# Two-layer transformer trunk with mixed attention, modulation and routed experts

A Trainium2 kernel in raw Bass, and a series of changes to it. Each change is traced through the code, then its result is given.

Python builds one list, `STEPS`, and every engine's program except the sync queue's walks it through `walk()`, which also hands out running counts of the `mmb` banks, the `trb` transposes and the gather slots. The sync queue loads weight tiles into the three-slot ring `wt`, while the GPSIMD queue first fills `mod_slot` views of `expert` with modulation weights and later gathers expert rows into the same buffer. The tensor engine multiplies into the two `mmb` banks, transposes into `trb`, and sums early modulation tiles and expert outputs in `acc`. The scalar engine copies PSUM out and raises `mm_free` and `t_free`, and the vector engine does norms, routing and dot products. Counting semaphores such as `mm_full`, `t_full`, `mod_full` and `w_in_slot` order the engines, and `weave` spreads the gathers over other steps by their assumed cost.

## The inputs

The reference program's inputs, by name, type and shape:

~~~text
x_prompt: float32 [1, 128, 1024]
x_sample: float32 [1, 256, 1024]
c: float32 [1, 1024]
cache_diff_k: float32 [1, 2, 128, 4, 2, 32]
cache_diff_v: float32 [1, 2, 128, 4, 64]
cache_mla_ckv: float32 [1, 2, 128, 128]
cache_mla_krope: float32 [1, 2, 128, 32]
cache_gqa_k: float32 [1, 2, 128, 2, 64]
cache_gqa_v: float32 [1, 2, 128, 2, 64]
c_ctx: float32 [1024]
w_mod: float32 [2, 1024, 6144]
b_mod: float32 [2, 6144]
w_in: float32 [2, 1024, 1952]
diff_lambda: float32 [2, 4, 32]
diff_subln_g: float32 [2, 64]
mla_q_norm_g: float32 [2, 256]
mla_kv_norm_g: float32 [2, 128]
mla_w_uq: float32 [2, 256, 384]
mla_w_ukv: float32 [2, 128, 512]
gqa_q_norm_g: float32 [2, 64]
gqa_k_norm_g: float32 [2, 64]
w_out: float32 [2, 1024, 1024]
ln1_g: float32 [2, 1024]
ln1_b: float32 [2, 1024]
ln2_g: float32 [2, 1024]
ln2_b: float32 [2, 1024]
peer_wq: float32 [2, 1024, 2048]
peer_keys: float32 [2, 8, 2, 128, 128]
peer_u: float32 [2, 16384, 1024]
peer_v: float32 [2, 16384, 1024]
~~~

## The kernel

This version passes the check below. Parts that the changes do not touch are left out, as marked.

~~~python
import itertools
import math
from contextlib import ExitStack
import concourse.bass as bass
from concourse import mybir
F32 = mybir.dt.float32
I32 = mybir.dt.int32
U32 = mybir.dt.uint32
ALU = mybir.AluOpType
ACT = mybir.ActivationFunctionType
X = mybir.AxisListType.X
P = 128
D = 1024
KT = D // P
L = 2
PAST = 128
GRID_W = 64
EPS = 1e-6
ALPHA = (2 * L) ** 0.25
N_EXP = 128 * 128
TOPK = 16
R_HEADS = 8
SLOTS = R_HEADS * TOPK
AQ, AK, AV, CQ, CKV, KR, GQ, GK, GV, WIN = 0, 256, 512, 768, 1024, 1152, 1184, 1696, 1824, 1952
CA_K, CA_V, CA_CKV, CA_KR, CA_GK, CA_GV, CA_N = 0, 256, 512, 640, 672, 800, 928
G_Q, G_K, G_SUB, G_KV, G_CQ, G_N = 0, 64, 128, 192, 320, 576
WT = 2048 + 256
IN_T = 8
IN_C = WIN // IN_T
OUT_T = 4
WQ_T = 8
MOD_T = 4
UQ_N = 384
UKV_N = 512
MATS = 20
SCALE = [32 ** -0.5] * 8 + [96 ** -0.5] * 4 + [64 ** -0.5] * 8
RING = 15
WRING = 3
HALF = SLOTS // 2
STRIP = 512
GELU_C = (2 / math.pi) ** 0.5
RROWS = 2
BLOCKS = {"P": (0,), "S": (1, 2)}
KEYS = {"P": 1, "S": 3}
KV = 3840
AREA = KV + 3968
def lambda_init(l):
    return 0.8 - 0.6 * math.exp(-0.3 * l)
COST = {"mod": 2.8, "madd": 1.3, "cols": 1.5, "ln1": 5.5, "h_t": 2.5, "win": 6.8, "prep": (1.2, 7, 2.6, 3), "k_t": 2, "q_t": 4, "q_rope": 1.5,
        "qm_t": 1, "cache_t": 2, "kv_mla": 5, "heads": 2, "mix": 1, "wout": 3.6, "ln_x": (2.5, 5.2, 2.5),
        "ln_h": 5.2, "route": 1.5, "topk": 4.7, "pick": (4.4, 6.5, 4.4, 6.5), "fin": (1.3, 6.5, 2.5), "idx_t": 1}
def cost_of(x):
    if x[:3] == ("win", 0, "S"):
        return 2.5
    c = COST[x[0]]
    return c[x[4]] if type(c) is tuple else c
PREP_PIECES = {"P": 2, "S": 4}
HEAD_TURNS = 3
WIN_ORDER = (3, 4, 5, 6, 7, 0, 1, 2)
def ln1_steps(l, s, b):
    return [("ln1", l, s, b, 0), ("h_t", l, s, b, 0)]
def win_steps(l, s):
    out = []
    for n in WIN_ORDER:
        out.append(("win", l, s, n, 0))
        if n == 4:
            out += [("prep", l, s, b, 0) for b in BLOCKS[s]]
        if n == 7:
            out += [("prep", l, s, b, i) for b in BLOCKS[s] for i in range(1, max(PREP_PIECES[s] - 1, 2))]
    if s == "S":
        out += [("prep", l, s, b, 3) for b in BLOCKS[s]]
    return out
def key_steps(l, s):
    out = [("k_t", l, s, b, 0) for b in BLOCKS[s]]
    if s == "S":
        out += [("cache_t", l, s, 0, 0)]
    return out + [("kv_mla", l, s, 0, 0)]
def block_steps(l, s, b):
    out = [("q_t", l, s, b, 0), ("q_rope", l, s, b, 0), ("qm_t", l, s, b, 0)]
    out += [("heads", l, s, b, i) for i in range(MATS + HEAD_TURNS)]
    out += [("mix", l, s, b, 0), ("h_t", l, s, b, 1)]
    out += [("wout", l, s, b, n) for n in range(OUT_T)]
    out += [("ln_x", l, s, b, i) for i in range(3)] + [("ln_h", l, s, b, 0), ("h_t", l, s, b, 2)]
    for n in range(WQ_T + 1):
        out += [("route", l, s, b, n)]
        if n >= 2:
            out += [("topk", l, s, b, n - 2)]
        if n - 2 == R_HEADS // 2 - 1:
            out += [("pick", l, s, b, i) for i in (0, 1)]
    return out + [("topk", l, s, b, R_HEADS - 1)] + [("pick", l, s, b, i) for i in (2, 3)] + [("idx_t", l, s, b, 0)]
def mod_steps(l, rows_=range(6)):
    return [("mod", l, "", row, c) for row in rows_ for c in range(MOD_T)]
def fill(steps, fillers, after):
    out, todo, due = [], list(fillers), 0
    for x in steps:
        out.append(x)
        due += after.get(x[0], 0)
        out += todo[:int(due)]
        todo, due = todo[int(due):], due % 1
    return out + todo
def between(steps, others):
    out, n = [], 0
    for i, x in enumerate(steps):
        out.append(x)
        to = len(others) * (i + 1) // len(steps)
        out, n = out + others[n:to], to
    return out
LEAD = HALF + 8
BLEND = "u" * LEAD + ("vvvv" + "uuuu") * ((SLOTS - LEAD) // 4) + "v" * (SLOTS - (SLOTS - LEAD))
H_BACK = 96
def weave(l, b, side):
    out = []
    cost, done = sum(cost_of(x) for x in side), 0
    count = {"u": 0, "v": 0}
    def gathers_to(n):
        while sum(count.values()) < n:
            at = sum(count.values())
            kind = BLEND[at]
            k = count[kind]
            run = len(BLEND[at:n]) - len(BLEND[at:n].lstrip(kind))
            if kind == "v":
                run = -(-run // 4) * 4
                if k == HALF:
                    out.append(("wdiag", l, "", b, 1))
            run = min(run, k // HALF * HALF + HALF - k)
            out.append((kind, l, "", b, (k, run)))
            count[kind] += run
            if kind == "u" and count[kind] % HALF == 0:
                out.append(("gelu", l, "", b, count[kind] // HALF - 1))
    gathers_to(4)
    for x in side:
        out.append(x)
        done += cost_of(x)
        gathers_to(4 + int((2 * SLOTS - 4) * done / cost))
    gathers_to(2 * SLOTS)
    return out
def fins(l, b):
    return [("fin", l, "", b, i) for i in range(3)]
def early_mod(x):
    return x[0] == "mod" and (x[1] == 0 or x[3] < 4)
def plan():
    p, s1, s2 = ln1_steps(0, "P", 0), ln1_steps(0, "S", 1), ln1_steps(0, "S", 2)
    win = win_steps(0, "P")
    first = mod_steps(0, (1, 0))
    steps = [("cond", 0, "", 0, 0)] + first[:2] + p[:1] + first[2:] + [("madd", 0, "", 0, 0), ("cols", 0, "", 0, 0)] + p[1:]
    steps += win[:1] + s1[:1] + win[1:5] + s1[1:] + s2[:1] + win[5:9] + s2[1:] + win[9:]
    prompt = key_steps(0, "P") + block_steps(0, "P", 0)
    mix, norm = prompt.index(("mix", 0, "P", 0, 0)), prompt.index(("ln_h", 0, "P", 0, 0))
    cut = prompt.index(("pick", 0, "P", 0, 1)) + 1
    project = prompt.index(("wout", 0, "P", 0, OUT_T - 1)) + 1
    rest = mod_steps(0, (5,)) + mod_steps(1, range(4))
    steps += fill(prompt[:mix], mod_steps(0, (2,)) + [("madd", 0, "", 0, 1)] + mod_steps(0, (3, 4)) + rest[:2],
                  {"k_t": 1, "kv_mla": 1, "q_t": 1, "qm_t": 2, "heads": 0.45})
    steps += prompt[mix:project] + [("madd", 0, "", 0, 2), ("cols", 0, "", 0, 1)] + fill(prompt[project:norm], rest[2:7], {"ln_x": 2})
    steps += fill(prompt[norm:cut], rest[7:] + [("madd", 0, "", 0, 3), ("cols", 1, "", 0, 0)], {"route": 1, "pick": 4})
    sample = win_steps(0, "S")
    early = [x for x in sample if x[0] == "win"]
    steps += weave(0, 0, between(prompt[cut:], early) + [x for x in sample if x[0] != "win"] + key_steps(0, "S")
                   + block_steps(0, "S", 1))
    steps += weave(0, 1, fins(0, 0) + block_steps(0, "S", 2) + mod_steps(1, (4, 5)) + [("cols", 1, "", 0, 1)])
    steps += weave(0, 2, fins(0, 1) + ln1_steps(1, "P", 0) + win_steps(1, "P") + key_steps(1, "P") + block_steps(1, "P", 0))
    steps += weave(1, 0, fins(0, 2) + ln1_steps(1, "S", 1) + ln1_steps(1, "S", 2) + win_steps(1, "S") + key_steps(1, "S")
                   + block_steps(1, "S", 1))
    steps += weave(1, 1, fins(1, 0) + block_steps(1, "S", 2))
    steps += weave(1, 2, fins(1, 1)) + fins(1, 2)
    return with_h(steps)
def with_h(steps):
    for i in range(3 * L):
        l, b = divmod(i, 3)
        at = next(j for j, x in enumerate(steps) if x[0] == "h_t" and x[1] == l and x[3:] == (b, 2))
        if i > 0:
            was = divmod(i - 1, 3)
            at = max(at, next(j for j, x in enumerate(steps) if x[0] == "v" and (x[1], x[3]) == was and x[4][0] >= H_BACK))
        assert at < steps.index(("u", l, "", b, (0, 4)))
        steps = steps[:at + 1] + [("h_b", l, "", b, 0)] + steps[at + 1:]
    return steps
def rows_wanted(x):
    kind, l, s, b, e = x
    st = {"P": 0, "S": 1}.get(s, int(b > 0))
    return tuple(16 * l + (2 * r + st if r < 6 else 6 + r) for r in
                 {("ln_x", 0): (2,), ("ln_x", 2): (6, 7), ("fin", 0): (5,), ("fin", 2): (8, 9)}.get((kind, e), ()))
def with_rows(steps):
    def after(i, x):
        kind, l, s, b, e = x
        if kind == "fin":
            return i - 2 if e == 0 else steps.index((kind, l, s, b, 0))
        return steps.index({0: ("wout", l, s, b, OUT_T - 2), 2: ("ln_x", l, s, b, 0)}[e])
# ... lines 188 to 198 left out
STEPS = with_rows(plan())
MODS = [x for x in STEPS if x[0] == "mod"]
EARLY = sum(early_mod(x) for x in MODS)
SUMS = sum(x[0] == "madd" for x in STEPS)
MOD_RING = RING // 2
assert all(early_mod(x) for x in MODS[:EARLY])
def route_banks(e, mm):
    return (mm + 1, mm) if e == 1 else (mm, mm + (e < WQ_T))
def banks_used(x):
    kind, l, s, i, e = x
    if early_mod(x):
        return 0, 0
    if kind == "heads":
        return int(e < MATS), int(2 <= e < MATS + 2)
    if kind == "route":
        return (e < WQ_T) + (e > 0), 0
    return {"idx_t": (0, 1), "gelu": (0, 1), "cond": (0, 1), "mod": (1, 0), "cols": (1, 0), "row": (2, 0), "h_t": (0, 2), "win": (1, 0), "k_t": (0, 2), "q_t": (1, 2), "qm_t": (0, 1),
            "cache_t": (0, 2), "kv_mla": (4 + KEYS.get(s, 0), 0), "wout": (1, 0)}.get(kind, (0, 0))
def walk():
    mm = t = slot = 0
    for x in STEPS:
        yield x, mm, t, slot
        a, b = banks_used(x)
        mm, t = mm + a, t + b
        if x[0] in "uv":
            slot += x[4][1]
GATHERS = [(x[0], (3 * x[1] + x[3]) * SLOTS + x[4][0] + i) for x in STEPS if x[0] in "uv" for i in range(x[4][1])]
def pair(i):
    return i // HALF * HALF + i % 4 * 16 + i % HALF // 4
# ... lines 228 to 254 left out
def trunk_program(nc, t_in, t_out):
    with ExitStack() as ctx:
        def sb(name, shape, dt=F32):
            return ctx.enter_context(nc.sbuf_tensor(name, shape, dt))
        def ps(name, shape):
            return ctx.enter_context(nc.psum_tensor(name, shape, F32))
        def sem(name):
            return ctx.enter_context(nc.semaphore(name))
# ... lines 263 to 302 left out
        def cut(t, at, shape):
            n = int(math.prod(shape))
            v = t[:, at:at + n]
            if len(shape) == 2:
                v = v.rearrange("p (a b) -> p a b", b=shape[1])
            if len(shape) == 3:
                v = v.rearrange("p (a b c) -> p a b c", b=shape[1], c=shape[2])
            return v
        def proj(b):
            j = max(b - 1, 0)
            return wide[:, j * WIN:(j + 1) * WIN]
        def part(l, b):
            return (3 * l + b) % 2
        def views(first, last, *shapes):
            out, at = [], first
            for shape in shapes:
                out.append(cut(area, at, shape))
                at += int(math.prod(shape))
            assert at <= last, (at, last)
            return out
# ... lines 323 to 333 left out
        t1, t2 = tmp[:, 0:640], tmp[:, 640:1280]
        def mod_slot(k):
            i = k % MOD_RING
            return expert[:, 2 * i:2 * i + 2, :].rearrange("p a d -> p (a d)")
# ... lines 338 to 385 left out
        def counter():
            seen = {}
            def count(name, n=1):
                seen[name] = seen.get(name, 0) + n
                return seen[name]
            return count
# ... lines 392 to 395 left out
        def _(sp):
            for dst, src in ((ident[:], t_in["ident"]), (cond_rows, t_in["cond"])):
                sp.dma_start(dst, src).then_inc(cond_in, 16)
            sp.dma_start(x[:, 0, :], t_in["x_prompt"]).then_inc(xp_in, 16)
            sp.wait_ge(mods_zero, 1)
            for ll in range(L):
                for st in range(2):
                    sp.dma_start(mods[16 * ll + st:16 * ll + 12:2, :], t_in["b_mod"][ll]).then_inc(mods_in, 16)
                sp.dma_start(mods[16 * ll + 12:16 * ll + 16, :], t_in["ln"][ll].rearrange("n c d -> (n c) d")
                             ).then_inc(mods_in, 16)
            for dst, src in ((gain[:], t_in["gain"].partition_broadcast(P)),
                             (dlam, t_in["dlam"].partition_broadcast(P)), (rope[:], t_in["rope"]),
                             (iota[:], t_in["iota"])):
                sp.dma_start(dst, src).then_inc(const_in, 16)
            sp.wait_ge(mod_full, 2 * MOD_T - 1)
            for i, (_, _, ring, n, what) in enumerate(loads):
                if ring == "tile":
                    if n >= WRING:
                        sp.wait_ge(mm_free, mm_after[tile_uses[n - WRING][2]])
                    src = t_in["w_" + what[0]][what[1], what[2]]
                    sp.dma_start(wt[:, n % WRING, 0:src.shape[-1]], src).then_inc(w_in_slot[n % WRING], 16)
                if i == WRING - 1:
                    for dst, src in ((x[:, 1, :], t_in["x_sample"][0:P, :]), (x[:, 2, :], t_in["x_sample"][P:2 * P, :])):
                        sp.dma_start(dst, src).then_inc(x_in, 16)
                if ring == "cache":
                    if n > 0:
                        end = max(i for i, y in enumerate(STEPS) if y[0] == "wout" and y[1] == n - 1 and y[3] == 2 and y[4] == 0)
                        sp.wait_ge(mm_free, mm_after[end])
                    sp.dma_start(cache[:], t_in["cache"][n]).then_inc(cache_in, 16)
            ys = 0
            for b, dst in ((0, t_out["y_prompt"]), (1, t_out["y_sample"][0:P, :]), (2, t_out["y_sample"][P:2 * P, :])):
                ys += 1
                sp.wait_ge(y_ready, ys)
                sp.dma_start(dst, x[:, b, :]).then_inc(y_stored, 16)
            sp.wait_ge(y_stored, 16 * ys)
        @block.gpsimd
        def _(pool):
            table = t_in["experts"].rearrange("e (h d) -> (e h) d", h=2)
            pool.memset(mods[:], 0.0).then_inc(mods_zero, 1)
            for k, (_, l, _, row, c) in enumerate(MODS[:EARLY]):
                if k >= MOD_RING:
                    pool.wait_ge(mod_full, k - MOD_RING + 1)
                pool.dma_start(mod_slot(k), t_in["w_mod"][l, MOD_T * row + c]).then_inc(mod_landed[k % MOD_RING], 16)
                if k == 1:
                    pool.memset(csp[:], 0.0).then_inc(mods_zero, 1)
                if k == MOD_RING - 1:
                    pool.memset(strip[:], 0.0).then_inc(strip_zero, 1)
            pool.wait_ge(mod_full, EARLY)
            halves = 0
            at_idx = {}
            for (kind, l, s, b, e), mm, t, slot in walk():
# ... lines 447 to 451 left out
                for k in range(k0, k0 + n):
# ... lines 453 to 456 left out
                    if kind == "v" and k == 0:
                        pool.wait_ge(t_free, at_idx[l, b] + 1)
                    if g >= RING:
                        was, i = GATHERS[g - RING]
                        pool.wait_ge(dot_ready if was == "u" else slot_done, i + 1)
                    if kind == "u":
                        at = eidx[:, part(l, b), k:k + 1]
# ... lines 464 to 468 left out
        def _(pe):
            n = counter()
            tile = sums = 0
            begun = set()
            def mm_bank(u):
                if u >= 2:
                    pe.wait_ge(mm_free, u - 1)
                return mmb[u % 2]
            def t_bank(u):
                if u >= 1:
                    pe.wait_ge(t_free, u)
                return trb
            def weights():
                nonlocal tile
                pe.wait_ge(w_in_slot[tile % WRING], 16 * (tile // WRING + 1))
                tile += 1
                return wt[:, (tile - 1) % WRING, :]
            for (kind, l, s, b, e), mm, t, slot in walk():
                B = BLOCKS.get(s, ())
                NB, KB = len(B), KEYS.get(s, 0)
                K = KB * P
                j = max(b - 1, 0)
                cols = slice(j * P, (j + 1) * P)
                if kind == "cond":
                    pe.wait_ge(cond_in, 32)
                    pe.wait_ge(cond_silu, 1)
                    pe.transpose(t_bank(t)[:, 0:16], cond_rows, ident[0:16, 0:16]).then_inc(t_full, 1)
                if kind == "mod":
                    k = n("mods") - 1
                    early = early_mod((kind, l, s, b, e))
                    if k == 0:
                        pe.wait_ge(t_free, 1)
                    if early:
                        if sums > 0:
                            pe.wait_ge(mods_summed, sums)
                        pe.wait_ge(mod_landed[k % MOD_RING], 16 * (k // MOD_RING + 1))
                        w, at_c, fresh = mod_slot(k), e * 256, e // 2 not in begun
                        begun.add(e // 2)
                    else:
                        bank = mm_bank(mm)
                        w, at_c, fresh = weights(), 0, True
                    at = 30 - 16 * l - 2 * b
                    for kt in range(KT):
                        q = 32 * (kt % 4)
                        m = pe.matmul((acc if early else bank)[q:q + 32, at_c:at_c + 256], csp[:, kt, at:at + 32],
                                      w[:, kt * 256:(kt + 1) * 256],
                                      start=fresh and kt < 4, stop=kt >= 4, skip_group_check=True)
                    m.then_inc(mod_full if early else mm_full, 1)
                if kind == "madd":
                    sums += 1
                    begun = set()
                if kind == "cols":
                    pe.wait_ge(mods_summed, sums)
                    if n("mods", 0) > EARLY:
                        pe.wait_ge(mod_added, n("mods", 0) - EARLY)
                    bank = mm_bank(mm)
                    at = 16 * l + 6 * e
                    for kt in range(KT):
                        m = pe.matmul(bank[:, 4 * kt:4 * kt + 4], mods[:, kt * P:(kt + 1) * P], sel[:, at:at + 4],
                                      start=True, stop=True)
                    m.then_inc(mm_full, 1)
                if kind == "row":
                    pe.wait_ge(mods_summed, sums)
                    if n("mods", 0) > EARLY:
                        pe.wait_ge(mod_added, n("mods", 0) - EARLY)
                    for half in range(2):
                        pe.matmul(mm_bank(mm + half)[:], sel[:, e:e + 1].to_broadcast([P, P]),
                                  mods[:, half * 512:half * 512 + 512], start=True, stop=True).then_inc(mm_full, 1)
                if kind == "h_t":
                    pe.wait_ge(tok_ready, n("tok"))
                    src = tok[:]
                    for half in range(2):
                        bank = t_bank(t + half)
                        for q in range(4):
                            c = 4 * half + q
                            m = pe.transpose(bank[:, q * P:(q + 1) * P], src[:, c * P:(c + 1) * P], ident[:])
                        m.then_inc(t_full, 1)
                if kind == "win":
                    if b == WIN_ORDER[0]:
                        pe.wait_ge(t_free, t)
                    bank = mm_bank(mm)
                    w = weights()
                    for jj in range(NB):
                        for kt in range(KT):
                            m = pe.matmul(bank[:, jj * 256:jj * 256 + IN_C], hT[:, kt, B[jj] * P:(B[jj] + 1) * P],
                                          w[:, kt * IN_C:(kt + 1) * IN_C], start=kt == 0, stop=kt == KT - 1)
                    m.then_inc(mm_full, 1)
                if kind == "wout":
                    if e == 0:
                        pe.wait_ge(t_free, t)
                    bank = mm_bank(mm)
                    w = weights()
                    for kt in range(KT):
                        m = pe.matmul(bank[:, 0:256], hT[:, kt, b * P:(b + 1) * P], w[:, kt * 256:(kt + 1) * 256],
                                      start=kt == 0, stop=kt == KT - 1)
                    m.then_inc(mm_full, 1)
                if kind == "k_t":
                    pe.wait_ge(prep_done, n("prep"))
                    pe.wait_ge(mm_free, mm)
                    p = proj(b)
                    bank = t_bank(t)
# ... lines 570 to 574 left out
                if kind == "q_t":
# ... lines 576 to 585 left out
                    bank = mm_bank(mm)
                    pe.wait_ge(t_free, t + 1)
                    for c in range(2):
                        m = pe.matmul(bank[:, 0:UQ_N], cqT[:, c, :], w[:, c * UQ_N:(c + 1) * UQ_N],
                                      start=c == 0, stop=c == 1)
                    m.then_inc(mm_full, 1)
                if kind == "qm_t":
                    if s == "S":
                        pe.wait_ge(roped, n("roped"))
                    else:
                        pe.wait_ge(mm_free, mm)
                    bank = t_bank(t)
                    for h in range(4):
# ... lines 599 to 608 left out
                if kind == "kv_mla":
                    pe.wait_ge(t_free, t)
                    ukv = weights()[:, 0:UKV_N].rearrange("p (h c) -> p h c", h=4)
                    for h in range(4):
                        bank = mm_bank(mm + h)
                        pe.matmul(bank[0:64, 0:K], ukv[:, h, 0:64], ckvT[:, 0:K], start=True, stop=True
                                  ).then_inc(mm_full, 1)
                    for kb in range(KB):
                        bank = mm_bank(mm + 4 + kb)
                        pe.matmul(bank[:, 0:256], ckvT[:, kb * P:(kb + 1) * P], ukv[:, :, 64:128], start=True, stop=True
                                  ).then_inc(mm_full, 1)
                if kind == "heads":
# ... lines 621 to 637 left out
                    def turns(m, u):
                        bank = t_bank(u)
                        pe.wait_ge(mm_free, at_mm[m] + 1)
                        for kb in range(KB):
                            tr = pe.transpose(bank[:, kb * P:(kb + 1) * P], E[:, m % 2, kb * P:(kb + 1) * P], ident[:])
                        tr.then_inc(t_full, 1)
                        at_t[m] = u
# ... lines 645 to 654 left out
                    def outputs(m):
                        if m % 8 == 0:
                            pe.wait_ge(o_free, n("obank") - 1)
                        pe.wait_ge(t_free, at_t[m] + 1)
                        for kb in range(KB):
                            o = pe.matmul(ob[:, (m % 8) * 64:(m % 8) * 64 + 64],
# ... lines 661 to 670 left out
                if kind == "route":
                    if e == 0:
                        pe.wait_ge(t_free, t)
                        at_wq = {}
                    at_q, at_s = route_banks(e, mm)
                    def queries():
                        bank = mm_bank(at_q)
                        w = weights()
                        for i in range(2):
                            for kt in range(KT):
                                m = pe.matmul(bank[:, i * P:(i + 1) * P], w[:, kt * 256 + i * P:kt * 256 + (i + 1) * P],
                                              hT[:, kt, b * P:(b + 1) * P], start=kt == 0, stop=kt == KT - 1)
                        m.then_inc(mm_full, 1)
                        at_wq[e] = at_q, w
                    def scored():
                        use, w = at_wq[e - 1]
                        bank = mm_bank(at_s)
                        pe.wait_ge(mm_free, use + 1)
                        for i in range(2):
                            m = pe.matmul(bank[:, i * P:(i + 1) * P], qT[:, (e - 1) % 2, i, :],
                                          w[:, 2048 + i * P:2048 + (i + 1) * P], start=True, stop=True)
                        m.then_inc(mm_full, 1)
                    if e == 1:
                        scored()
# ... lines 695 to 707 left out
                if kind == "h_b":
                    pe.wait_ge(t_free, t)
                    if 3 * l + b > 0:
                        pe.wait_ge(dot_ready, SLOTS * (3 * l + b))
                    for kt in range(KT):
                        pe.transpose(hb[:, kt * P:(kt + 1) * P], hT[:, kt, b * P:(b + 1) * P], ident[:]).then_inc(h_placed, 1)
                if kind == "v":
                    k0, cnt = e
                    for k in range(k0, k0 + cnt, 4):
                        g = slot + k - k0
                        h, c = k // HALF, k % HALF // 4
                        if k == 0 and 3 * l + b > 0:
                            pe.wait_ge(acc_read, 3 * l + b)
                        if k == 0 and 3 * l + b == 0:
                            pe.wait_ge(mods_summed, SUMS)
                        if k % HALF == 0:
                            pe.wait_ge(strip_ready, 2 * (3 * l + b) + h + 1)
                        at = 32 * c
                        for half, i in itertools.product(range(2), range(4)):
                            cs = slice(half * 512, half * 512 + 512)
                            if half == 0:
                                pe.wait_ge(landed[(g + i) % RING], 16 * ((g + i) // RING + 1))
                            m = pe.matmul(acc[32 * i:32 * i + 32, cs], strip[:, i, at:at + 32],
                                          expert[:, (g + i) % RING, cs], start=k < 4, stop=False,
                                          skip_group_check=True)
                            if half == 1:
                                m.then_inc(slot_done, 1)
        @block.scalar
        def _(act):
            n = counter()
            def link(ins):
                ins.then_inc(a_seq, 1)
                act.wait_ge(a_seq, n("a_seq"))
            def mm_copy(dst, src_of, u):
                act.wait_ge(mm_full, n("mm_full"))
                act.activation(dst, src_of(mmb[u % 2]), ACT.Copy).then_inc(mm_free, 1)
            def weigh(src):
                for q in range(2):
                    rows_ = slice(HALF * q, HALF * q + HALF)
                    act.activation(strip[rows_, :, q:STRIP:34],
                                   src[rows_, q:P:2].rearrange("p (i c) -> p i c", i=4), ACT.Copy).then_inc(strip_half, 1)
                act.wait_ge(strip_half, n("strip_half", 2))
                act.sem_inc(strip_ready, 1)
            def t_wait(u):
                act.wait_ge(t_full, n("t_full"))
                return trb
            at_cols = {}
            act.wait_ge(cond_in, 32)
            act.activation(cond_e, cond_rows, ACT.Exp, scale=-1.0).then_inc(cond_exp, 1)
            for (kind, l, s, b, e), mm, t, slot in walk():
                B = BLOCKS.get(s, ())
                NB, KB = len(B), KEYS.get(s, 0)
                K = KB * P
                j = max(b - 1, 0)
                cols = slice(j * P, (j + 1) * P)
                if kind == "cond":
                    bank = t_wait(t)
                    act.wait_ge(mods_zero, 2)
                    act.activation(csp[:, :, 30:32], bank[:, 0:16].rearrange("p (s c) -> p c s", s=2), ACT.Copy
                                   ).then_inc(t_free, 1)
                if (kind, l, b, e) == ("h_t", 0, 1, 0):
                    act.wait_ge(lam_dots, 2 * L)
                    act.activation(small[:, 8:8 + 2 * L], small[:, 0:2 * L], ACT.Exp).then_inc(lam_exp, 1)
                if kind == "mod" and not early_mod((kind, l, s, b, e)):
                    n("mm_full")
                    act.wait_ge(mod_added, n("mods"))
                    if mm > 0:
                        act.wait_ge(mm_free, mm)
                    act.sem_inc(mm_free, 1)
                if kind == "row":
                    k = n("rows") - 1
                    if k >= RROWS:
                        act.wait_ge(rows_used, k - RROWS + 1)
                    for half in range(2):
                        mm_copy(rows[:, k % RROWS, half * 512:half * 512 + 512], lambda bk: bk[:], mm + half)
                if kind == "cols":
                    mm_copy(mod_t[:, l, e], lambda bk: bk[:, 0:4 * KT].rearrange("p (a c) -> p a c", c=4), mm)
                    at_cols[l, e] = mm
                if kind == "h_t" and e != 1:
                    act.wait_ge(mm_free, at_cols[l, e // 2] + 1)
                    c = mod_t[:, l, e // 2]
                    st = int(b > 0)
                    for half in range(2):
                        bank = t_wait(t + half)
                        for q in range(4):
                            kt = 4 * half + q
                            m = act.activation(hT[:, kt, b * P:(b + 1) * P], bank[:, q * P:(q + 1) * P], ACT.Identity,
                                               bias=c[:, kt, st:st + 1], scale=c[:, kt, 2 + st:3 + st])
                        m.then_inc(t_free, 1)
                if kind == "h_t" and e == 1:
                    for half in range(2):
                        bank = t_wait(t + half)
                        act.activation(hT[:, 4 * half:4 * half + 4, b * P:(b + 1) * P],
                                       bank[:].rearrange("p (a c) -> p a c", a=4), ACT.Copy).then_inc(t_free, 1)
                if kind == "win":
                    if b == WIN_ORDER[0] and s == "S":
                        act.wait_ge(kv_stored, n("kv_out", 0))
                    dst = wide[:, 0:NB * WIN].rearrange("p (j c) -> p j c", j=NB)[:, :, b * IN_C:(b + 1) * IN_C]
                    mm_copy(dst, lambda bk: bk[:, 0:NB * 256].rearrange("p (j c) -> p j c", j=NB)[:, :, 0:IN_C], mm)
                if kind == "prep" and e == PREP_PIECES[s] - 1:
                    n("prep_out")
                if kind == "k_t":
                    bank = t_wait(t)
                    act.activation(kdT[:, :, cols], bank[:, 0:256].rearrange("p (a c) -> p a c", a=2), ACT.Copy)
                    act.activation(kgT[:, cols], bank[:, 256:384], ACT.Copy)
                    act.activation(ckvT[:, cols], bank[:, 384:512], ACT.Copy).then_inc(t_free, 1)
                    bank = t_wait(t + 1)
                    for h in range(4):
                        m = act.activation(kmT[64:96, h, cols], bank[64:96, 0:P], ACT.Copy)
                    m.then_inc(t_free, 1)
                if kind == "q_t":
                    routed = n("routed", 2) - 2
                    if routed > 0:
                        act.wait_ge(idx_ready, routed)
                    bank = t_wait(t)
                    act.activation(qdT, bank[:, 0:256].rearrange("p (a c) -> p a c", a=2), ACT.Copy, scale=SCALE[0])
                    act.activation(cqT, bank[:, 256:512].rearrange("p (a c) -> p a c", a=2), ACT.Copy).then_inc(t_free, 1)
                    bank = t_wait(t + 1)
                    act.activation(qgT, bank[:].rearrange("p (a c) -> p a c", a=4), ACT.Copy, scale=SCALE[-1]
                                   ).then_inc(t_free, 1)
                    mm_copy(qm, lambda bk: bk[:, 0:UQ_N], mm)
                if kind == "qm_t":
                    bank = t_wait(t)
                    act.activation(qmT[0:96], bank[0:96, :].rearrange("p (a c) -> p a c", a=4), ACT.Copy,
                                   scale=SCALE[8]).then_inc(t_free, 1)
                if kind == "cache_t":
                    kc = slice(2 * P, 3 * P)
                    bank = t_wait(t)
                    act.activation(kdT[:, :, kc], bank[:, 0:256].rearrange("p (a c) -> p a c", a=2), ACT.Copy)
                    act.activation(kgT[:, kc], bank[:, 256:384], ACT.Copy)
                    act.activation(ckvT[:, kc], bank[:, 384:512], ACT.Copy).then_inc(t_free, 1)
                    bank = t_wait(t + 1)
                    for h in range(4):
                        m = act.activation(kmT[64:96, h, kc], bank[64:96, 0:P], ACT.Copy)
                    m.then_inc(t_free, 1)
                if kind == "kv_mla":
                    for h in range(4):
# ... lines 845 to 847 left out
                if kind == "heads":
                    def turned(m, u):
                        bank = t_wait(u)
                        act.activation(ET[:, m % 2, 0:K], bank[:, 0:K], ACT.Copy).then_inc(t_free, 1)
                    if e == 0:
                        at_mm = {}
                    at_mm[e] = mm
                    m = e - 1
                    if 0 <= m < MATS:
                        act.wait_ge(nmax_ready, n("nmax"))
                        act.activation(E[:, m % 2, 0:K], mmb[at_mm[m] % 2][:, 0:K], ACT.Exp, bias=neg_max[:, m:m + 1],
                                       accum_out=row_sum[:, m:m + 1]).then_inc(mm_free, 1)
                    if 2 <= e < MATS + 2:
                        turned(e - 2, t)
                if kind == "wout" and e == 0 and s == "P":
                    act.wait_ge(prep_done, n("prep_out", 0))
                    act.wait_ge(mm_free, mm)
                    p = proj(b)
                    for name, c0, c1 in (("diff_k", AK, AV), ("diff_v", AV, CQ), ("mla_ckv", CKV, KR),
# ... lines 867 to 873 left out
                    def scored():
                        head = n("head") - 1
                        if head >= 2:
                            act.wait_ge(topk_done, head - 1)
                        mm_copy(rs[:, (e - 1) % 2], lambda bk: bk[:, 0:256].rearrange("p (i c) -> p i c", i=2), at_s)
# ... lines 879 to 915 left out
        def _(v):
            n = counter()
            def link(ins):
                ins.then_inc(v_seq, 1)
                v.wait_ge(v_seq, n("v_seq"))
            def inv_sqrt(dst, src, scale):
                w = src.shape[-1]
                link(v.tensor_scalar(newton[:, 0:w], src, scale, EPS, ALU.mult, ALU.add))
                newton_steps(dst)
            def newton_steps(dst):
                w = dst.shape[-1]
                val, t = newton[:, 0:w], newton[:, 12:12 + w]
                link(v.tensor_scalar(t.bitcast(U32), val.bitcast(U32), 1, None, ALU.logical_shift_right))
                link(v.tensor_scalar(dst.bitcast(U32), t.bitcast(U32), -1.0, float(0x5F3759DF), ALU.mult, ALU.add))
                for _ in range(3):
                    link(v.tensor_tensor(t, dst, dst, ALU.mult))
                    link(v.scalar_tensor_tensor(out=t, in0=t, scalar=-0.5, in1=val, op0=ALU.mult, op1=ALU.mult))
                    link(v.scalar_tensor_tensor(out=dst, in0=t, scalar=1.5, in1=dst, op0=ALU.add, op1=ALU.mult))
            def normed(dst, src):
                for c in range(2):
                    link(v.bn_stats(small[:, 16 + 6 * c:22 + 6 * c], src[:, c * 512:(c + 1) * 512]))
                link(v.bn_aggr(small[:, 28:30], small[:, 16:28]))
                inv_sqrt(small[:, 30:31], small[:, 29:30], 1.0)
                link(v.tensor_scalar(dst, src, small[:, 28:29], small[:, 30:31], ALU.subtract, ALU.mult))
            def squares(p, c0, c1, dst):
                link(v.tensor_tensor_reduce(t1[:, 0:c1 - c0], p[:, c0:c1], p[:, c0:c1], 1.0, 0.0,
                                            ALU.mult, ALU.add, dst))
            def rms(p, c0, c1, g0, l, scale):
                link(v.scalar_tensor_tensor(out=p[:, c0:c1], in0=p[:, c0:c1], scalar=scale,
                                            in1=gain[:, l, g0:g0 + c1 - c0], op0=ALU.mult, op1=ALU.mult))
            def head_squares(p, heads):
                w = heads * 64
                link(v.tensor_tensor(t1[:, 0:w], p, p, ALU.mult))
                link(v.tensor_reduce(small[:, 34:34 + heads], t1[:, 0:w].rearrange("p (h d) -> p h d", d=64), X, ALU.add))
            def head_rms(p, heads, gains):
                p3 = p.rearrange("p (h d) -> p h d", d=64)
                link(v.tensor_tensor(p3, p3, small[:, 34:34 + heads].unsqueeze(2).to_broadcast([P, heads, 64]), ALU.mult))
                for h0, h1, g in gains:
                    link(v.tensor_tensor(p3[:, h0:h1], p3[:, h0:h1], g.unsqueeze(1).to_broadcast([P, h1 - h0, 64]),
                                         ALU.mult))
# ... lines 956 to 966 left out
            def row():
                k = n("row") - 1
                v.wait_ge(mm_free, at_row[k] + 2)
                return rows[:, k % RROWS, :]
# ... lines 971 to 987 left out
            def lambdas():
                v.wait_ge(const_in, 16 * N_CONST)
                for l in range(L):
                    for i in range(2):
                        v.tensor_tensor_reduce(t1[:, 64 * l + 32 * i:64 * l + 32 * i + 32],
                                               dlam[:, l, 64 * i:64 * i + 32], dlam[:, l, 64 * i + 32:64 * i + 64], 1.0,
                                               0.0, ALU.mult, ALU.add, small[:, 2 * l + i:2 * l + i + 1]
                                               ).then_inc(lam_dots, 1)
                    link(v.tensor_scalar(gain[:, l, G_SUB:G_KV], gain[:, l, G_SUB:G_KV], 1.0 - lambda_init(l), None,
                                         ALU.mult))
            def lambda_ends():
                v.wait_ge(lam_exp, 1)
                for l in range(L):
                    link(v.tensor_scalar(neglam[:, l:l + 1], small[:, 9 + 2 * l:10 + 2 * l],
                                         small[:, 8 + 2 * l:9 + 2 * l], -lambda_init(l), ALU.subtract, ALU.add))
            full = 0
            for (kind, l, s, b, e), mm, t, slot in walk():
                B = BLOCKS.get(s, ())
                NB, KB = len(B), KEYS.get(s, 0)
                K = KB * P
# ... lines 1008 to 1230 left out
N_CONST = 4
_OUTS = (("y_prompt", (P, D)), ("y_sample", (2 * P, D)), ("diff_k", (L, P, 256)), ("diff_v", (L, P, 256)),
         ("mla_ckv", (L, P, 128)), ("mla_krope", (L, P, 32)), ("gqa_k", (L, P, 128)), ("gqa_v", (L, P, 128)))
def _tiled(w, width):
    import numpy as np
    layers, rows, cols = w.shape
    v = w.reshape(layers, rows // P, P, cols // width, width)
    return np.ascontiguousarray(v.transpose(0, 3, 2, 1, 4)).reshape(layers, cols // width, P, rows // P * width)
# ... lines 1239 to 1250 left out
def kernel(x_prompt, x_sample, c, cache_diff_k, cache_diff_v, cache_mla_ckv, cache_mla_krope,
# ... lines 1252 to 1257 left out
    A = np.asarray
# ... lines 1259 to 1265 left out
    arrays = {
        "ident": np.eye(P, dtype=np.float32),
        "iota": np.tile(np.arange(TOPK, dtype=np.float32), (P, 1)),
# ... lines 1269 to 1288 left out
    t_in = {k: nc.dram_tensor(f"in_{k}", v.shape, F32, kind="ExternalInput").ap() for k, v in arrays.items()}
    t_out = {k: nc.dram_tensor(f"out_{k}", shape, F32, kind="ExternalOutput").ap() for k, shape in _OUTS}
# ... lines 1291 to 1298 left out
~~~

## The check

Each version is built for the chip and then run in the instruction-level simulator with its race detector on. The run must end, and the outputs must be finite and agree with the reference within bounds. A version can fail by a data race (a PSUM bank conflict among them), a semaphore race, a deadlock, NaN or inf, wrong values, a read of memory that it has not written, or a refusal by the build. The simulator fills memory that was never written with NaN and refuses most reads of bytes that still belong to an earlier tile.

## Change 1, to the kernel above

~~~diff
--- before.py
+++ after.py
@@ -50,8 +50,6 @@
         "qm_t": 1, "cache_t": 2, "kv_mla": 5, "heads": 2, "mix": 1, "wout": 3.6, "ln_x": (2.5, 5.2, 2.5),
         "ln_h": 5.2, "route": 1.5, "topk": 4.7, "pick": (4.4, 6.5, 4.4, 6.5), "fin": (1.3, 6.5, 2.5), "idx_t": 1}
 def cost_of(x):
-    if x[:3] == ("win", 0, "S"):
-        return 2.5
     c = COST[x[0]]
     return c[x[4]] if type(c) is tuple else c
 PREP_PIECES = {"P": 2, "S": 4}
@@ -153,10 +151,7 @@
                   {"k_t": 1, "kv_mla": 1, "q_t": 1, "qm_t": 2, "heads": 0.45})
     steps += prompt[mix:project] + [("madd", 0, "", 0, 2), ("cols", 0, "", 0, 1)] + fill(prompt[project:norm], rest[2:7], {"ln_x": 2})
     steps += fill(prompt[norm:cut], rest[7:] + [("madd", 0, "", 0, 3), ("cols", 1, "", 0, 0)], {"route": 1, "pick": 4})
-    sample = win_steps(0, "S")
-    early = [x for x in sample if x[0] == "win"]
-    steps += weave(0, 0, between(prompt[cut:], early) + [x for x in sample if x[0] != "win"] + key_steps(0, "S")
-                   + block_steps(0, "S", 1))
+    steps += weave(0, 0, prompt[cut:] + win_steps(0, "S") + key_steps(0, "S") + block_steps(0, "S", 1))
     steps += weave(0, 1, fins(0, 0) + block_steps(0, "S", 2) + mod_steps(1, (4, 5)) + [("cols", 1, "", 0, 1)])
     steps += weave(0, 2, fins(0, 1) + ln1_steps(1, "P", 0) + win_steps(1, "P") + key_steps(1, "P") + block_steps(1, "P", 0))
     steps += weave(1, 0, fins(0, 2) + ln1_steps(1, "S", 1) + ln1_steps(1, "S", 2) + win_steps(1, "S") + key_steps(1, "S")
@@ -407,7 +402,7 @@
                              (dlam, t_in["dlam"].partition_broadcast(P)), (rope[:], t_in["rope"]),
                              (iota[:], t_in["iota"])):
                 sp.dma_start(dst, src).then_inc(const_in, 16)
-            sp.wait_ge(mod_full, 2 * MOD_T - 1)
+            sp.wait_ge(mod_full, 4)
             for i, (_, _, ring, n, what) in enumerate(loads):
                 if ring == "tile":
                     if n >= WRING:
~~~

The change drops the 2.5 cost of layer-0 sample `win` steps, places those steps after the prompt's remaining steps instead of spreading them with `between`, and lowers the sync queue's wait on `mod_full` to 4. Two things are to be checked: whether each `u` gather still follows the write of its `eidx` column, and whether the first `wt` loads are safe once `mod_full` is 4.

After `cut`, `prompt` still holds three `route`, four `topk`, `pick` 2 and 3 and `idx_t`, costing 4.5 + 18.8 + 10.9 + 1 = 35.2. With 82 for `win_steps(0, "S")`, 11 for the key steps and 162.2 for block 1, the side list costs 290.4. `weave` allows `4 + int((2 * SLOTS - 4) * done / cost)` gathers, so after `pick` 3, with `done` at 34.2, 33 are placed.

Columns 0 to 63 belong to heads 0 to 3, whose `pick` 0 and 1 stand before `cut`. `BLEND` opens with 72 `u`, so column 64 is the 65th gather and needs `done` of 70.3. GPSIMD and the vector engine both walk this one list, in which no `u` stands ahead of its `pick`; the diff leaves the waits between the two engines as they were.

The sync queue's tile loads are the only printed writers of `wt`, and `weights()` reads a slot only after `w_in_slot`. Early `mod` matmuls read `mod_slot(k)`, a view of `expert`, and write `acc`. Tiles 0 to 2 therefore replace nothing in use. The first seven early loads wait on no `mod_full`, so count 4 is reached.

Verdict: it passes the check.

Result: the version passed the check.

## Change 2, on top of change 1

~~~diff
--- before.py
+++ after.py
@@ -96,13 +96,6 @@
         out += todo[:int(due)]
         todo, due = todo[int(due):], due % 1
     return out + todo
-def between(steps, others):
-    out, n = [], 0
-    for i, x in enumerate(steps):
-        out.append(x)
-        to = len(others) * (i + 1) // len(steps)
-        out, n = out + others[n:to], to
-    return out
 LEAD = HALF + 8
 BLEND = "u" * LEAD + ("vvvv" + "uuuu") * ((SLOTS - LEAD) // 4) + "v" * (SLOTS - (SLOTS - LEAD))
 H_BACK = 96
@@ -497,8 +490,8 @@
                         if sums > 0:
                             pe.wait_ge(mods_summed, sums)
                         pe.wait_ge(mod_landed[k % MOD_RING], 16 * (k // MOD_RING + 1))
-                        w, at_c, fresh = mod_slot(k), e * 256, e // 2 not in begun
-                        begun.add(e // 2)
+                        w, at_c, fresh = mod_slot(k), e * 256, e not in begun
+                        begun.add(e)
                     else:
                         bank = mm_bank(mm)
                         w, at_c, fresh = weights(), 0, True
~~~

The change deletes the unused `between` and tracks `begun` per 256-column tile `e` instead of per pair `e // 2` when setting `start` for early `mod` matmuls. Two things are to be checked: whether partial sums of several rows in one bank of `acc` keep accumulating until their `madd`, and whether each tile's first matmul after a `madd` overwrites what `acc` held before.

Tile `e` goes to `acc` columns from `e * 256`, so tiles 0 and 1 share one 512-column bank, and 2 and 3 the other. Before the first `madd`, `mod_steps(0, (1, 0))` runs row 1 over `e` 0 to 3, then row 0. By the Trainium skill's PSUM page, a starting matmul clears the written bits of the whole 2 KiB bank in its quadrant, and a later non-starting matmul overwrites where a bit is clear.

For row 1, `e` 0 starts and sets the bits of columns 0:256. Now `e` 1 is also `fresh`: its start clears them again. Row 0 then meets `e` 0 with `fresh` false and those bits clear, so it overwrites. Its `csp` slice has 32 columns, zero except for output rows 0 and 1, so row 1's sums at rows 2 and 3 of each quadrant become zero. Columns 512:768 lose theirs in the same way through `e` 3.

After a `madd`, `begun = set()` makes each tile's first matmul start, so old contents are overwritten; that place holds. Rows 2 and 3 of `mods` nevertheless lack half of row 1's product, and `cols` carries the loss into `hT` and every output.

Verdict: it gives wrong values.

Result: the version gave wrong values.

~~~text
output 0 (1, 128, 1024): relative error 1.933e-01 (under 2e-2 is asked for); farthest at (0, 37, 123): -0.24338611960411072 for 1.722960114479065
output 1 (1, 256, 1024): relative error 5.318e-01 (under 2e-2 is asked for); farthest at (0, 171, 660): -2.1982710361480713 for 3.546868085861206
output 2 (1, 2, 128, 4, 2, 32): relative error 1.919e-01 (under 2e-2 is asked for); farthest at (0, 1, 13, 2, 1, 12): -0.026783034205436707 for 0.8633437752723694
output 3 (1, 2, 128, 4, 64): relative error 1.932e-01 (under 2e-2 is asked for); farthest at (0, 1, 81, 1, 24): 0.5228315591812134 for -0.6017299890518188
output 4 (1, 2, 128, 128): relative error 1.960e-01 (under 2e-2 is asked for); farthest at (0, 1, 109, 83): 3.361497402191162 for 0.8384691476821899
[cut]
~~~

## Change 3, on top of change 1

This one passes the check and is taken as given; later changes start from it.

~~~diff
--- before.py
+++ after.py
@@ -96,13 +96,6 @@
         out += todo[:int(due)]
         todo, due = todo[int(due):], due % 1
     return out + todo
-def between(steps, others):
-    out, n = [], 0
-    for i, x in enumerate(steps):
-        out.append(x)
-        to = len(others) * (i + 1) // len(steps)
-        out, n = out + others[n:to], to
-    return out
 LEAD = HALF + 8
 BLEND = "u" * LEAD + ("vvvv" + "uuuu") * ((SLOTS - LEAD) // 4) + "v" * (SLOTS - (SLOTS - LEAD))
 H_BACK = 96
@@ -402,7 +395,7 @@
                              (dlam, t_in["dlam"].partition_broadcast(P)), (rope[:], t_in["rope"]),
                              (iota[:], t_in["iota"])):
                 sp.dma_start(dst, src).then_inc(const_in, 16)
-            sp.wait_ge(mod_full, 4)
+            sp.wait_ge(mod_full, 2 * MOD_T - 1)
             for i, (_, _, ring, n, what) in enumerate(loads):
                 if ring == "tile":
                     if n >= WRING:
~~~

## Change 4, on top of change 3

~~~diff
--- before.py
+++ after.py
@@ -395,7 +395,7 @@
                              (dlam, t_in["dlam"].partition_broadcast(P)), (rope[:], t_in["rope"]),
                              (iota[:], t_in["iota"])):
                 sp.dma_start(dst, src).then_inc(const_in, 16)
-            sp.wait_ge(mod_full, 2 * MOD_T - 1)
+            sp.wait_ge(mod_full, 4)
             for i, (_, _, ring, n, what) in enumerate(loads):
                 if ring == "tile":
                     if n >= WRING:
@@ -739,7 +739,6 @@
             def t_wait(u):
                 act.wait_ge(t_full, n("t_full"))
                 return trb
-            at_cols = {}
             act.wait_ge(cond_in, 32)
             act.activation(cond_e, cond_rows, ACT.Exp, scale=-1.0).then_inc(cond_exp, 1)
             for (kind, l, s, b, e), mm, t, slot in walk():
@@ -756,7 +755,9 @@
                 if (kind, l, b, e) == ("h_t", 0, 1, 0):
                     act.wait_ge(lam_dots, 2 * L)
                     act.activation(small[:, 8:8 + 2 * L], small[:, 0:2 * L], ACT.Exp).then_inc(lam_exp, 1)
-                if kind == "mod" and not early_mod((kind, l, s, b, e)):
+                if kind == "mod" and early_mod((kind, l, s, b, e)):
+                    n("mods")
+                elif kind == "mod":
                     n("mm_full")
                     act.wait_ge(mod_added, n("mods"))
                     if mm > 0:
@@ -768,21 +769,7 @@
                         act.wait_ge(rows_used, k - RROWS + 1)
                     for half in range(2):
                         mm_copy(rows[:, k % RROWS, half * 512:half * 512 + 512], lambda bk: bk[:], mm + half)
-                if kind == "cols":
-                    mm_copy(mod_t[:, l, e], lambda bk: bk[:, 0:4 * KT].rearrange("p (a c) -> p a c", c=4), mm)
-                    at_cols[l, e] = mm
-                if kind == "h_t" and e != 1:
-                    act.wait_ge(mm_free, at_cols[l, e // 2] + 1)
-                    c = mod_t[:, l, e // 2]
-                    st = int(b > 0)
-                    for half in range(2):
-                        bank = t_wait(t + half)
-                        for q in range(4):
-                            kt = 4 * half + q
-                            m = act.activation(hT[:, kt, b * P:(b + 1) * P], bank[:, q * P:(q + 1) * P], ACT.Identity,
-                                               bias=c[:, kt, st:st + 1], scale=c[:, kt, 2 + st:3 + st])
-                        m.then_inc(t_free, 1)
-                if kind == "h_t" and e == 1:
+                if kind == "h_t":
                     for half in range(2):
                         bank = t_wait(t + half)
                         act.activation(hT[:, 4 * half:4 * half + 4, b * P:(b + 1) * P],
~~~

The change lowers the sync wait on `mod_full` to 4, removes the scalar engine's `cols` handling, makes every `h_t` a plain copy, and counts early `mod` steps in its `n("mods")`. Two things are to be checked: whether `mm_full` and `mm_free` stay in step across `cols`, and whether `mod_added` reaches every count the scalar engine waits for.

`banks_used` still gives `cols` one bank, and the tensor engine still runs it: use 0, in `mmb[0]`, ending with `m.then_inc(mm_full, 1)`. The scalar engine no longer counts that `mm_full` or raises `mm_free` for it. The next bank user is the prompt's first `win`, use 1, in `mmb[1]`.

At that `win` the scalar `mm_copy` makes its first `n("mm_full")`, so it waits for 1, which `cols` has already supplied. The tensor engine holds its own `win` matmuls behind `pe.wait_ge(t_free, t)` with `t` at 3, the count that the scalar engine's last `h_t` copy raises. The scalar queue's very next instruction is the `win` copy, with its wait satisfied, while `mmb[1]` has had no matmul. It reads a bank never written.

The second place is faulty too. The tensor engine's waits use `n("mods", 0) - EARLY`, with `EARLY` 40 and eight late `mod` steps, so they ask `mod_added` for at most 8; the scalar engine would ask for 41. Those late steps sit in the second `weave`, far behind the first `win`, so the unwritten read comes first.

Verdict: it reads memory that it has not written, or goes out of bounds.

Result: the version read memory that it had not written, or went out of bounds.

~~~text
RuntimeError: Attempt to read data for psum tensor mmb1 (id: 3) accessed memory that's uninitialized
~~~

## Change 5, on top of change 3

~~~diff
--- before.py
+++ after.py
@@ -50,6 +50,8 @@
         "qm_t": 1, "cache_t": 2, "kv_mla": 5, "heads": 2, "mix": 1, "wout": 3.6, "ln_x": (2.5, 5.2, 2.5),
         "ln_h": 5.2, "route": 1.5, "topk": 4.7, "pick": (4.4, 6.5, 4.4, 6.5), "fin": (1.3, 6.5, 2.5), "idx_t": 1}
 def cost_of(x):
+    if x[:3] == ("win", 0, "S"):
+        return 2.5
     c = COST[x[0]]
     return c[x[4]] if type(c) is tuple else c
 PREP_PIECES = {"P": 2, "S": 4}
@@ -395,7 +397,7 @@
                              (dlam, t_in["dlam"].partition_broadcast(P)), (rope[:], t_in["rope"]),
                              (iota[:], t_in["iota"])):
                 sp.dma_start(dst, src).then_inc(const_in, 16)
-            sp.wait_ge(mod_full, 2 * MOD_T - 1)
+            sp.wait_ge(mod_full, 4)
             for i, (_, _, ring, n, what) in enumerate(loads):
                 if ring == "tile":
                     if n >= WRING:
~~~

The change gives layer-0 sample `win` steps a cost of 2.5 in `cost_of`, which moves the gathers that `weave` places among them, and lowers the sync queue's wait on `mod_full` to 4. Two things are to be checked: whether every `u` gather past `HALF` still comes after its `eidx` columns are written, and whether the first `wt` loads may start at that `mod_full` count.

Eight layer-0 sample `win` steps now cost 2.5 instead of 6.8, so the first `weave` side list totals 256.0: 35.2 left of the prompt, 47.6 for `win` and `prep`, 11 for keys and 162.2 for block 1. After `pick` 3, `done` is 34.2 and `gathers_to` gets 4 + int(252 × 34.2 / 256) = 37.

Column 64 is the 65th gather, because `BLEND` starts with 72 `u`, and it needs `done` of 61.97. That falls at block 2's `prep` piece 1, behind `pick` 3 and `idx_t`. Columns below `HALF` are settled by `pick` 0 and 1 before the weave. The order of gathers is fixed by `BLEND`, and `GATHERS` is built from `STEPS`, so ring indices agree on all engines.

At `mod_full` 4 the sync queue starts tiles 0 to 2, which carry no `mm_free` wait as `n < WRING`. Early matmuls take weights from `mod_slot(k)` in `expert`, not from `wt`, and `weights()` waits for `w_in_slot` before any slot is read. Those first loads meet no reader. Seven `mod_slot` loads go out with no `mod_full` wait, so the count arrives.

Verdict: it passes the check.

Result: the version passed the check.

## Change 6, on top of change 3

~~~diff
--- before.py
+++ after.py
@@ -395,7 +395,7 @@
                              (dlam, t_in["dlam"].partition_broadcast(P)), (rope[:], t_in["rope"]),
                              (iota[:], t_in["iota"])):
                 sp.dma_start(dst, src).then_inc(const_in, 16)
-            sp.wait_ge(mod_full, 2 * MOD_T - 1)
+            sp.wait_ge(mod_full, 4)
             for i, (_, _, ring, n, what) in enumerate(loads):
                 if ring == "tile":
                     if n >= WRING:
@@ -486,39 +486,18 @@
                     early = early_mod((kind, l, s, b, e))
                     if k == 0:
                         pe.wait_ge(t_free, 1)
-                    if early:
-                        if sums > 0:
-                            pe.wait_ge(mods_summed, sums)
-                        pe.wait_ge(mod_landed[k % MOD_RING], 16 * (k // MOD_RING + 1))
-                        w, at_c, fresh = mod_slot(k), e * 256, e // 2 not in begun
-                        begun.add(e // 2)
-                    else:
-                        bank = mm_bank(mm)
-                        w, at_c, fresh = weights(), 0, True
+                    if early and k >= 2:
+                        pe.wait_ge(mod_added, k - 1)
+                    bank = acc[:, k % 2 * 512:k % 2 * 512 + 256] if early else mm_bank(mm)
+                    w = weights()
                     at = 30 - 16 * l - 2 * b
                     for kt in range(KT):
                         q = 32 * (kt % 4)
-                        m = pe.matmul((acc if early else bank)[q:q + 32, at_c:at_c + 256], csp[:, kt, at:at + 32],
-                                      w[:, kt * 256:(kt + 1) * 256],
-                                      start=fresh and kt < 4, stop=kt >= 4, skip_group_check=True)
+                        m = pe.matmul(bank[q:q + 32, 0:256], csp[:, kt, at:at + 32], w[:, kt * 256:(kt + 1) * 256],
+                                      start=kt < 4, stop=kt >= 4, skip_group_check=True)
                     m.then_inc(mod_full if early else mm_full, 1)
-                if kind == "madd":
-                    sums += 1
-                    begun = set()
-                if kind == "cols":
-                    pe.wait_ge(mods_summed, sums)
-                    if n("mods", 0) > EARLY:
-                        pe.wait_ge(mod_added, n("mods", 0) - EARLY)
-                    bank = mm_bank(mm)
-                    at = 16 * l + 6 * e
-                    for kt in range(KT):
-                        m = pe.matmul(bank[:, 4 * kt:4 * kt + 4], mods[:, kt * P:(kt + 1) * P], sel[:, at:at + 4],
-                                      start=True, stop=True)
-                    m.then_inc(mm_full, 1)
                 if kind == "row":
-                    pe.wait_ge(mods_summed, sums)
-                    if n("mods", 0) > EARLY:
-                        pe.wait_ge(mod_added, n("mods", 0) - EARLY)
+                    pe.wait_ge(mod_added, n("mods", 0))
                     for half in range(2):
                         pe.matmul(mm_bank(mm + half)[:], sel[:, e:e + 1].to_broadcast([P, P]),
                                   mods[:, half * 512:half * 512 + 512], start=True, stop=True).then_inc(mm_full, 1)
@@ -707,7 +686,7 @@
                         if k == 0 and 3 * l + b > 0:
                             pe.wait_ge(acc_read, 3 * l + b)
                         if k == 0 and 3 * l + b == 0:
-                            pe.wait_ge(mods_summed, SUMS)
+                            pe.wait_ge(mod_added, EARLY)
                         if k % HALF == 0:
                             pe.wait_ge(strip_ready, 2 * (3 * l + b) + h + 1)
                         at = 32 * c
~~~

The change lowers the sync wait on `mod_full` to 4 and, on the tensor engine, feeds early `mod` matmuls from `weights()`, alternates their `acc` bank, waits on `mod_added`, and drops `madd` and `cols`. Two things are to be checked: whether `w_in_slot` can rise before early matmuls raise `mod_full` to 4, and whether every `mm_full` the scalar engine awaits at `cols` has a producer.

The first early `mod` on the tensor engine now runs `w = weights()`. With `tile` at 0 that is `pe.wait_ge(w_in_slot[0], 16)`. The only printed producer of `w_in_slot` is the sync queue's tile load, which stands behind `sp.wait_ge(mod_full, 4)`.

`mod_full` is raised only by `m.then_inc(mod_full if early else mm_full, 1)` after an early matmul group, and it is 0. The tensor engine waits for tile 0, tile 0 waits for four groups, and no group can start before tile 0. The circle is closed. The GPSIMD queue issues seven `mod_slot` loads that nobody reads and stops at load 7, which needs `mod_full` 1.

At `cols` the scalar engine still calls `mm_copy`, whose first `n("mm_full")` asks for 1. The tensor engine's `cols` branch is gone, so that step has no producer. Even past the first circle, the tensor engine's second `h_t` transpose would need `t_free` 2, which the scalar engine raises only behind this wait, so a second circle lies there. The first comes earlier in the tensor queue, at `mod` number 0, and nothing can proceed.

Verdict: it deadlocks.

Result: the version deadlocked.

~~~text
DeadlockException: Deadlock detected!
simulate(): machine quiescent with 42 timeline(s) still parked — deadlock:
  core 0 I-13058: parked on SemWait { wait: SyncWait { sync_type: semaphore, id: 121, ant_name: Some("mm_full"), wait_mode: sem_ge_imm, wait_value: Some(1), wait_reg: None }, receive_overhead_ns: 8 }
  core 0 I-13060: parked on DeviceAcquire { device: Engine { engine: Activation, component: WAIT_STAGE }, role: OTHER, parts: DeviceParts { mask: 65535, mode: 0 } }
  core 0 I-14671: parked on SemWait { wait: SyncWait { sync_type: semaphore, id: 109, ant_name: Some("mod_full"), wait_mode: sem_ge_imm, wait_value: Some(8), wait_reg: None }, receive_overhead_ns: 7 }
  core 0 I-14674: parked on DeviceAcquire { device: Engine { engine: DVE, component: WAIT_STAGE }, role: OTHER, parts: DeviceParts { mask: 65535, mode: 0 } }
[cut]
~~~
